# A change to a kernel

A Trainium2 kernel in Tile. Each change is traced through the code before it is run; then its result is given, and at the end why.

## The inputs

From the reference program:

~~~python
D_MODEL = 2048
BATCH = 1
SEQ = 512
DEPTH = 1
GRID_W = 64
CTX_LEN = 256
EPS = 1e-6
NEG_INF = -1e30
CONV_CH = D_MODEL // 4
CONV_K = 31
NA_HEADS = 16
NA_HD = D_MODEL // 32
NA_DIM = NA_HEADS * NA_HD
NA_KH_MAX = 8
NA_KW = 16
NA_QB = 16
NA_KB = 32
HG_HEADS = 4
HG_DK = D_MODEL // 16
HG_DV = HG_DK
HG_DIM = HG_HEADS * HG_DK
HG_CHUNK = 64
MIX_DIM = CONV_CH + NA_DIM + HG_DIM
OFF_NA = 2 * CONV_CH
OFF_HG = OFF_NA + 3 * NA_DIM
IN_DIM = OFF_HG + 5 * HG_DIM
N_GROUPS = 4
EXP_PER_GROUP = 8
N_EXPERTS = N_GROUPS * EXP_PER_GROUP
TOP_K = 2
D_EXPERT = D_MODEL // 4
MOE_BLOCK = 128
kernel_name = "hybrid_conv_natten_hgrn2_hmoe_dit"
_drawn_inputs = setup_inputs
def setup_inputs(seed: int = 0) -> dict:
    key = jax.random.key(seed)
    ks = jax.random.split(key, 26)
    f32 = jnp.float32
    D = D_MODEL
    inv = D ** -0.5
    def nrm(k, shape, s):
        return jax.random.normal(k, shape, f32) * s
    return {
        "x": nrm(ks[0], (BATCH, SEQ, D), 1.0),
        "c": nrm(ks[1], (BATCH, D), 1.0),
        "ctx": nrm(ks[2], (BATCH, CTX_LEN, D), 1.0),
        "c_ctx": nrm(ks[3], (D,), 1.0),
        "w_ada": nrm(ks[4], (DEPTH, D, 6 * D), 0.5 * inv),
        "b_ada": nrm(ks[5], (DEPTH, 6 * D), 0.02),
        "g_mix": 1.0 + nrm(ks[6], (DEPTH, D), 0.02),
        "g_ffn": 1.0 + nrm(ks[7], (DEPTH, D), 0.02),
        "w_in": nrm(ks[8], (DEPTH, D, IN_DIM), inv),
        "conv_w": nrm(ks[9], (DEPTH, CONV_K, CONV_CH), CONV_K ** -0.5),
        "conv_b": nrm(ks[10], (DEPTH, CONV_CH), 0.02),
        "conv_ln_g": 1.0 + nrm(ks[11], (DEPTH, CONV_CH), 0.02),
        "conv_ln_b": nrm(ks[12], (DEPTH, CONV_CH), 0.02),
        "na_rpb": nrm(ks[13], (DEPTH, NA_HEADS, 2 * NA_KH_MAX - 1, 2 * NA_KW - 1), 0.1),
        "hgrn_lb": nrm(ks[14], (DEPTH, 2, HG_DIM), 0.5),
        "hgrn_norm_g": 1.0 + nrm(ks[15], (DEPTH, HG_DIM), 0.02),
        "w_out": nrm(ks[16], (DEPTH, MIX_DIM, D), MIX_DIM ** -0.5),
        "w_router_group": nrm(ks[17], (DEPTH, D, N_GROUPS), inv),
        "b_router_group": nrm(ks[18], (DEPTH, N_GROUPS), 0.01),
        "w_router_expert": nrm(ks[19], (DEPTH, D, N_EXPERTS), inv),
        "b_router_expert": nrm(ks[20], (DEPTH, N_EXPERTS), 0.01),
        "w_exp_gate": nrm(ks[21], (DEPTH, N_EXPERTS, D, D_EXPERT), inv),
        "w_exp_up": nrm(ks[22], (DEPTH, N_EXPERTS, D, D_EXPERT), inv),
        "w_exp_down": nrm(ks[23], (DEPTH, N_EXPERTS, D_EXPERT, D), D_EXPERT ** -0.5),
        "g_final": 1.0 + nrm(ks[24], (D,), 0.02),
    }
def setup_inputs(seed=0):
    import zlib
    import numpy as np
    out = dict(_drawn_inputs(seed))
    spreads = {}
    factors = {'ctx': 2.679,
     'b_ada': 2.992,
     'g_mix': 8.0,
     'g_ffn': 4.912,
     'conv_b': 33.758,
     'conv_ln_g': 24.355,
     'conv_ln_b': 23.146,
     'na_rpb': 8.0,
     'hgrn_norm_g': 8.0,
     'b_router_group': 7.736,
     'b_router_expert': 8.0,
     'g_final': 8.318}
    for name, (base, spread) in spreads.items():
        noise = np.random.default_rng([zlib.crc32(name.encode()), seed]).standard_normal(out[name].shape)
        drawn = base * np.exp(spread * noise) if base else spread * noise
        out[name] = jnp.asarray(drawn.astype(out[name].dtype))
    for name, factor in factors.items():
        out[name] = (out[name] * factor).astype(out[name].dtype)
    return out
~~~

## The kernel

This version passes the check below. Parts that the changes do not touch are left out, as marked.

~~~python
from collections import deque
from contextlib import ExitStack
import concourse.bass as bass
import concourse.tile as tile
from concourse import mybir
from concourse._compat import with_exitstack
F32 = mybir.dt.float32
F32R = mybir.dt.float32r
BF16 = mybir.dt.bfloat16
U8 = mybir.dt.uint8
AF = mybir.ActivationFunctionType
ALU = mybir.AluOpType
AX = mybir.AxisListType
PSUM = bass.MemoryType.PSUM
P = 128
D = 2048
KT = D // P
T = 512
L = 256
# ... lines 20 to 24 left out
NE = 32
NL = 4 + NE
# ... lines 27 to 38 left out
STEPS = (0, 3, 3, 2, 2, 1, 1, 1, 1, 1, 1, 0, 0)
# ... lines 40 to 44 left out
def hybrid_block_kernel(ctx: ExitStack, tc: tile.TileContext, I, out):
# ... lines 46 to 48 left out
    const = ctx.enter_context(tc.tile_pool(name="const", bufs=1))
# ... lines 50 to 52 left out
    def bank(name):
        return psum.tile([P, 512], F32, name=name, tag="bg")
    s_work, s_x = (ctx.enter_context(ExitStack()) for _ in range(2))
    slab = ctx.enter_context(tc.tile_pool(name="slab", bufs=1))
    work = s_work.enter_context(tc.tile_pool(name="work", bufs=1))
    xpool = s_x.enter_context(tc.tile_pool(name="xpool", bufs=1, side="right"))
    vec = work.tile([P, I["vec"].shape[1]], F32, name="vec")
    nc.sync.dma_start(vec, I["vec"])
    cf = const.tile([P, 256], F32, name="cf")
    nc.sync.dma_start(cf, I["cf"])
    onesc = work.tile([P, P], F32, name="onesc")
    nc.gpsimd.memset(onesc, 1.0 / 512)
    ident = cf[:, 0:128]
# ... lines 66 to 79 left out
    mods = const.tile([P, 6, KT, 2], F32, name="mods")
# ... lines 81 to 98 left out
    def split(w, n=512, scale=None):
        wh, wl = split_tiles(n)
        if scale:
            nc.scalar.mul(wh, w, scale)
            nc.vector.scalar_tensor_tensor(wl, w, scale, wh.bitcast(F32), op0=ALU.mult, op1=ALU.subtract)
        else:
            nc.scalar.copy(wh, w)
            nc.vector.tensor_sub(wl, w, wh.bitcast(F32))
        return wh, wl
    cs = work.tile([P, KT, 32], F32, name="cs", tag="bias", bufs=2)
    nc.gpsimd.memset(cs, 0.0)
    nc.vector.tensor_copy(cs[:, :, 0:2], sc)
    xs = []
    for k in range(KT):
        x_t = t2(f"x{k}")
        nc.sync.dma_start(x_t, I["xT"][k])
        xs.append(x_t)
    seq = deque()
# ... lines 117 to 119 left out
    def head_load():
        n, k, q = seq.popleft()
        if n == "st":
            w = raw("w_st")
            nc.sync.dma_start(w[:, 0:384], I["w_st"][k, q])
        else:
# ... lines 126 to 131 left out
            nc.sync.dma_start(w, I["w_ada1"][k, :, 2 * q:2 * q + 2])
        here[n, k, q] = w
    def head_get(*key):
        while seq and (len(here) < AHEAD or key not in here):
            head_load()
        return here.pop(key)
    ss = bank("ss")
    for k in range(KT):
        sq = t2("sq")
        nc.scalar.activation(sq, xs[k], AF.Square)
        if k % 4 == 0:
            acc0 = sq
        else:
            nc.vector.tensor_add(acc0, acc0, sq)
# ... lines 146 to 149 left out
    def head_mm(k, q, acc):
        w = head_get("ada", k, q)
        for i in range(2):
            kt = 2 * q + i
            g = kt % 4
            nc.tensor.matmul(acc[32 * g:32 * g + 32, 0:256], cs[:, kt, :], w[:, 256 * i:256 * i + 256],
                             start=kt < 4, stop=kt >= KT - 4, tile_position=(0, 32 * g))
    def head_mods(k, a_s):
        pm = bank("pm")
# ... lines 159 to 162 left out
        nc.vector.tensor_scalar(mods[:, 1, k, :], pm[:, 2:4], b_ada[:, k:k + 1], None, op0=ALU.add)
        nc.vector.tensor_scalar(mods[:, 0, k, :], t, g_mix[:, k:k + 1], None, op0=ALU.mult)
    def modulated(k):
        x_t, a, b = xs[k], mods[:, 0, k, 0:1], mods[:, 1, k, 0:1]
        nc.scalar.activation(xh[:, k, 0:T], x_t, AF.Identity, bias=b, scale=a)
# ... lines 168 to 177 left out
    def start_products(k):
        units_ = []
        for u in range(NSTART):
            if k == 0:
                ps0[u] = (mmbank if u < 4 else bank)(f"p_start{u}")
            wh, wl = wst[k, u // 3]
            sl = slice(128 * (u % 3), 128 * (u % 3) + 128)
            units_.append((ps0[u], wh[:, sl], wl[:, sl]))
# ... lines 186 to 191 left out
    def run(q, n):
        for _ in range(min(n, len(q))):
            q.popleft()()
# ... lines 195 to 200 left out
    def head_rows(k):
        acc = bank("acc")
        for q in range(8):
            head_mm(k, q, acc)
        a_s = t1("a_s")
        nc.scalar.copy(a_s, acc[:, 0:256])
        return a_s
    def head_tile(k):
        nc.vector.tensor_mul(xs[k], xs[k], rstd)
        for half in range(2):
            wst[k, half] = split(head_get("st", k, half)[:, 0:384], 384)
# ... lines 212 to 221 left out
    def context():
        acc = None
        for j, x_t in enumerate(xcs):
            sq = t2("sq", shape=[P, 2, L])
            nc.scalar.activation(sq, x_t, AF.Square)
            if j:
                nc.gpsimd.tensor_tensor(acc, acc, sq, op=ALU.add)
            else:
                acc = sq
# ... lines 231 to 234 left out
        ssc = bank("ssc")
        for j in range(2):
            nc.tensor.matmul(ssc[:, 0:L], ones, acc[:, j], start=j == 0, stop=j == 1)
# ... lines 238 to 245 left out
        rows = r[:, None, :].to_broadcast([P, 2, L])
        for j in range(LEAD + 8):
            if j < 8:
                nc.gpsimd.tensor_tensor(xcs[j], xcs[j], rows, op=ALU.mult)
            j -= LEAD
            if j < 0:
                continue
            for i in range(2):
                k, x_t = 2 * j + i, xcs[j][:, i]
                nc.scalar.activation(x_t, x_t, AF.Identity, bias=mods[:, 1, k, 1:2], scale=mods[:, 0, k, 1:2])
            h, l = (t[:, 2 * j:2 * j + 2, T:S] for t in (xh, xl))
            nc.scalar.copy(h, xcs[j])
# ... lines 258 to 261 left out
    for v in range(3):
        m = t1("cm")
        nc.sync.dma_start(m, I["cmask"][:, v])
        nc.gpsimd.tensor_copy(cmask[:, v], m)
    for v in range(0, 8, 4):
        m = t2("lm", shape=[P, 4, P])
        nc.sync.dma_start(m, I["lmask"][:, v:v + 4])
# ... lines 269 to 274 left out
    taps = deque()
    stages = deque()
    mod_ops, late_ops = deque(), deque()
    def step(n=1):
        cost, rest = 0.0, []
        for _ in range(n):
            while stages:
                try:
                    y = next(stages[0])
                    cost += y if isinstance(y, float) else LEVEL if callable(y) else STEP
                    if callable(y):
                        rest.append(y)
                    break
                except StopIteration:
                    stages.popleft()
        return cost, rest
    def rest_of_mods():
        loads = deque()
        def load(j, kt):
            w = raw("w_ada2")
            nc.sync.dma_start(w, I["w_ada2"][j, :, kt])
            loads.append(w)
# ... lines 297 to 299 left out
        def one(j, kt):
# ... lines 301 to 304 left out
            if kt == 0:
                accs[j] = t2("m_acc") if j < 12 else ob["pool"].tile([P, 512], F32, name="m_acc", tag="m_acc", bufs=2)
                nc.vector.tensor_scalar(accs[j], loads.popleft(), s, None, op0=ALU.mult)
            else:
                nc.vector.scalar_tensor_tensor(accs[j], loads.popleft(), s, accs[j],
                                               op0=ALU.mult, op1=ALU.add)
        def total(j):
            a = accs.pop(j)
            sums = bank("sums")
            for i in range(4):
                nc.tensor.matmul(sums[32 * i:32 * i + 32, 0:128], ones[:, 0:32], a[:, cc(i)], start=True, stop=True,
                                 tile_position=(0, 32 * i))
            rows = t1("rows", shape=[P, 128]) if j < 12 else ob["pool"].tile([P, 128], F32, name="rows", tag="rows")
            nc.scalar.copy(rows, sums[:, 0:128])
            yield
            pm = bank("pm")
            nc.tensor.matmul(pm[:, 0:4], rows, strips if j < 12 else lastc[:, 2 * KT:], start=True, stop=True)
            cols = small("cols", 4) if j < 12 else ob["pool"].tile([P, 4], F32, name="cols", tag="cols")
            nc.scalar.copy(cols, pm[:, 0:4])
            yield
            which, k0 = j // 4, 4 * (j % 4)
            m = mods[:, 2 + which, k0:k0 + 4, 0]
# ... lines 327 to 334 left out
        mod_ops.append(first)
        sums = None
        for j, kt in seq:
            ops = mod_ops if j < 12 else late_ops
            ops.append(lambda j=j, kt=kt: one(j, kt))
            if j % 12 and kt in SUMS:
                ops.append(sums)
# ... lines 342 to 345 left out
    def conv_in(j, pa_, pg):
        hp = t2("hp")
        nc.scalar.activation(hp, pg, AF.Sigmoid)
        nc.vector.tensor_mul(hp, pa_, hp)
        mix[j] = t2(f"mix{j}")
        def tap(k):
# ... lines 352 to 355 left out
            o, i = slice(max(0, -d), T - max(0, d)), slice(max(0, d), T - max(0, -d))
            nc.vector.scalar_tensor_tensor(mix[j][:, o], hp[:, i], conv_w[:, j, k:k + 1], mix[j][:, o],
                                           op0=ALU.mult, op1=ALU.add)
        for k in [CK // 2] + [k for k in range(CK) if k != CK // 2]:
            taps.append(lambda k=k: tap(k))
    def conv_norm(calm):
# ... lines 362 to 366 left out
        pmu, mu = bank("mu"), t2("cmu")
        nc.tensor.matmul(pmu, onesc, tot, start=True, stop=True)
        nc.scalar.copy(mu, pmu)
        yield
        sqs = []
        for j in range(4):
            nc.vector.tensor_tensor(mix[j], mix[j], mu, op=ALU.subtract)
            sqs.append(t2("csq"))
            nc.scalar.activation(sqs[j], mix[j], AF.Square)
            yield
        for j in range(3):
            nc.gpsimd.tensor_tensor(sqs[0], sqs[0], sqs[j + 1], op=ALU.add)
        yield
        yield
        var = bank("var")
        nc.tensor.matmul(var, onesc, sqs[0], start=True, stop=True)
        v, r = t2("rs_v"), t2("rs_r")
        nc.scalar.copy(v, var)
# ... lines 385 to 395 left out
        while not calm():
            yield
        for j in range(4):
            nc.scalar.activation(mix[j], mix[j], AF.Silu, bias=ln_b[:, j:j + 1], scale=ln_g[:, j:j + 1])
    def chunks(t):
        return t.rearrange("p (c t) -> p c t", t=P)
    def cc(c):
        return slice(128 * c, 128 * c + 128)
# ... lines 404 to 421 left out
    def copy_in(ps):
        v, vc = t2("iv"), t1("ivc")
        nc.scalar.copy(v, ps[0])
        nc.scalar.copy(vc, ps[1][:, 0:L])
# ... lines 426 to 430 left out
    def hgrn(h, z, vals, q, g):
# ... lines 432 to 436 left out
        A = t2("A")
# ... lines 438 to 462 left out
        def products(b, keys, queries, other=0):
            for c in range(4):
                for j in range(2):
                    s_, t_ = 128 * c + 64 * j, 128 * c + 64 * (j ^ other)
                    nc.tensor.matmul(b[64 * j:64 * j + 64, t_:t_ + 64], keys[:, s_:s_ + 64], queries[:, t_:t_ + 64],
                                     start=True, stop=True, tile_position=(0, 64 * j))
        def quarter(t, j, i):
            return t[64 * j:64 * j + 64, :, 64 * i:64 * i + 64]
        def take(b, l):
            for j in range(2):
                if l == 6:
                    nc.scalar.copy(quarter(chunks(A), j, 1 - j), quarter(chunks(b), j, 1 - j))
                    continue
                mk = quarter(lmask, j, j)[:, l:l + 1].to_broadcast([64, 4, 64])
                to, new = quarter(chunks(A), j, j), quarter(chunks(b), j, j)
                if l == 0:
                    nc.vector.tensor_tensor(to, new, mk, op=ALU.mult)
                else:
                    nc.vector.copy_predicated(to, mk, new)
        def level_mm(l):
            b = lv[l] = bank("lv")
# ... lines 484 to 486 left out
        b0, b1 = bank("vt0"), bank("vt1")
        for c in range(4):
            nc.tensor.transpose(b0[:, cc(c)], iv[:, cc(c)], ident)
        for c in range(2):
            nc.tensor.transpose(b1[:, cc(c)], ivc[:, cc(c)], ident)
        yield level(0)
        v, vc = t2("vtok"), t1("vtokc")
        nc.scalar.copy(v, b0)
        nc.scalar.copy(vc, b1[:, 0:L])
# ... lines 496 to 512 left out
        bt = [bank("kt0"), bank("kt1"), bank("ktc")]
        ktl = [t2("ktl0"), t2("ktl1"), t2("ktlc")]
        for d in range(2):
            for c in order[d][:3]:
                nc.tensor.transpose(bt[d][:, cc(c)], kh[d][:, cc(c)], ident)
            for c in range(2):
                nc.tensor.transpose(bt[2][:, cc(2 * d + c)], z[d][2][:, cc(c)], ident)
        yield
        nc.scalar.copy(ktl[0][:, 0:384], bt[0][:, 0:384])
        nc.vector.tensor_copy(ktl[1][:, 128:512], bt[1][:, 128:512])
        nc.scalar.copy(ktl[2], bt[2])
        pd = bank("pdiag")
        products(pd, ks[0], q)
        yield
        take(pd, 7)
        ps = bank("ps")
# ... lines 529 to 531 left out
        S_ = []
        for d in range(2):
            S_.append(work.tile([P, P], F32, name="S0", tag="st", bufs=4))
            nc.vector.tensor_copy(S_[d], ps[:, cc(d)])
        yield
        o = bank("o")
        for n in range(4):
            if n < 3:
                ps = bank("ps")
# ... lines 541 to 557 left out
        sq = t2("osq")
        nc.scalar.activation(sq, o, AF.Square)
        yield
        ms = bank("ms")
        nc.tensor.matmul(ms, ones, sq, start=True, stop=True)
# ... lines 563 to 578 left out
    def bias_of(h):
        run_ = t1("run", shape=[P, RUN])
        src = I["rpb"]
# ... lines 582 to 585 left out
        B = work.tile([P, 4, 256], F32, name="bias", tag="bias", bufs=2)
# ... lines 587 to 594 left out
    HALF = (slice(0, 64), slice(64, 128))
    def keys_in(ps):
        kx = [work.tile([P, S], F32R, name="kx", tag="kx", bufs=4) for _ in range(2)]
        kl, klc = t2("kl", F32R), t1("klc", F32R)
        for h, hs in enumerate(HALF):
            nc.scalar.copy(units(kx[h][hs, 0:T]), by_unit(ps[0][hs]))
            nc.scalar.copy(kx[h][hs, T:S], ps[1][hs, 0:L])
            nc.vector.tensor_tensor(units(kl[hs]), by_unit(ps[0][hs]), units(kx[h][hs, 0:T].bitcast(F32)), op=ALU.subtract)
            nc.vector.tensor_tensor(klc[hs], ps[1][hs, 0:L], kx[h][hs, T:S].bitcast(F32), op=ALU.subtract)
        for h, hs in enumerate(HALF):
            nc.gpsimd.dma_start(kx[h][HALF[1 - h], 0:T], kl[hs])
            nc.gpsimd.dma_start(kx[h][HALF[1 - h], T:S], klc[hs])
        return kx
    def values_in(ps):
        t, c = t2("vT"), t1("vC")
        nc.scalar.copy(units(t), by_unit(ps[0]))
        nc.scalar.copy(c, ps[1][:, 0:L])
        return t, c
    def queries_in(ps):
        qx = [t2(f"qx{h}", F32R) for h in range(2)]
        ql = t2("ql", F32R)
        for h, hs in enumerate(HALF):
            nc.scalar.copy(units(qx[h][hs]), by_unit(ps[0][hs]))
            nc.gpsimd.dma_start(qx[h][HALF[1 - h]], qx[h][hs])
            nc.vector.tensor_tensor(units(ql[hs]), by_unit(ps[0][hs]), units(qx[h][hs].bitcast(F32)), op=ALU.subtract)
        return qx, ql
    def attention(p, kx, vv, qq):
        vT, vC = vv
        b = [bank(f"vt{i}") for i in range(3)]
        srcs = [vT[:, 64 * u:64 * u + 128] for u in range(7)] + [vC[:, 0:128], vC[:, 128:256]]
        for i, s_ in enumerate(srcs):
            nc.tensor.transpose(b[i // 4][:, cc(i % 4)], s_, ident)
        bias = [bias_of(2 * p + h) for h in range(2)]
# ... lines 628 to 630 left out
        nc.scalar.copy(vb_, b[1])
        nc.vector.tensor_copy(vx, b[2][:, 0:128])
        vtile = [(va_, vb_, vx)[i // 4][:, cc(i % 4)] for i in range(9)]
        while "q" not in qq:
# ... lines 635 to 640 left out
        for n in range(7):
            j = n - 3
            if j >= 0:
                if o is None:
                    o = bank("o")
                for t in range(4):
                    vt = vtile[U0[j] + 2 * t] if t < 2 else vtile[5 + t]
                    for h, hs in enumerate(HALF):
                        nc.tensor.matmul(o[hs, cc(j)], vt[:, hs], ptS[j, h][:, cc(t)], start=t == 0, stop=t == 3,
                                         tile_position=(0, 64 * h))
            j = n - 1
            if 0 <= j < 4:
                for h in range(2):
                    rs = small("rs")
                    nc.vector.reciprocal(rs, sums[j, h])
                    nc.scalar.mul(sS[j, h], sS[j, h], rs)
            if n < 4:
                u = 64 * U0[n]
                scs = [bank("sc") for _ in HALF]
                for h in range(2):
                    nc.tensor.matmul(scs[h], qx[h][:, cc(n)], pair_of(kx[h], u, T), start=True, stop=False)
                for h, hs in enumerate(HALF):
                    nc.tensor.matmul(scs[h], ql[hs, cc(n)], pair_of(kx[h][hs], u, T), start=False, stop=True)
                for h, s_ps in enumerate(scs):
# ... lines 665 to 667 left out
                    nc.vector.tensor_tensor_reduce(s_.rearrange("p (a b) -> p a b", a=2),
                                                   s_ps.rearrange("p (a b) -> p a b", a=2),
                                                   pair_of(bias[h], 256 * v, 768), -1.0, 3.0e38,
                                                   op0=ALU.add, op1=ALU.min, accum_out=nm)
                    nc.scalar.activation(s_, s_, AF.Exp, bias=nm, scale=-1.0, accum_out=sm)
                    sums[n, h] = sm
            j = n - 2
            if 0 <= j < 4:
                for h in range(2):
                    pt = bank("pt")
                    for t in range(4):
                        nc.tensor.transpose(pt[:, cc(t)], sS[j, h][:, cc(t)], ident)
                    x = ptS[j, h] = t2("pts")
                    if h:
                        nc.scalar.copy(x, pt)
                    else:
                        nc.vector.tensor_copy(x, pt)
# ... lines 685 to 689 left out
    jobs = deque()
    got = {}
    count = {"conv": 0, "h": 0, "p": 0}
    def finish(n, ps):
# ... lines 694 to 706 left out
        elif n == "v":
            got["qq"] = {}
            stages.append(attention(count["p"], got["k"], values_in(ps), got["qq"]))
# ... lines 710 to 712 left out
        if all(m in got for m in HEAD):
            zf, zb, i, q, g = (got.pop(m) for m in HEAD)
            stages.append(hgrn(count["h"], (zf, zb), i, q, g))
            count["h"] += 1
    ticks = deque()
    def add_tick(load, mm, scale=None):
        ticks.append((load, mm, scale))
    state = {}
    def in_unit(u):
        n = order[u][0]
        both = n in BOTH
        for q in range(KT // 4):
            def load(w, q=q):
                nc.sync.dma_start(w, I["w_in"][u - NSTART, :, 4 * q:4 * q + 4])
            def mm(wh, wl, q=q):
# ... lines 728 to 731 left out
                for i in range(4):
                    kt = 4 * q + i
                    for p, sl in ((p0, slice(0, T)),) + (((p1[:, 0:L], slice(T, S)),) if both else ()):
                        terms.append((p, wh[:, cc(i)], wl[:, cc(i)], xh[:, kt, sl], xl[:, kt, sl], kt == 0, kt == KT - 1))
                products(terms)
                if q == KT // 4 - 1:
                    ps = state["ps"]
                    jobs.append(lambda: finish(n, ps))
# ... lines 740 to 744 left out
    ob, pl = {}, {}
    TWO = (slice(0, NL), slice(64, 64 + NL))
    waiting = deque()
    def out_tile(dt, po):
        xt = ob["xt"].pop(dt)
        if dt == KT - 1:
            nc.scalar.copy(ob["logs"][0][TWO[0]], pl["log"][TWO[0]])
        nc.vector.scalar_tensor_tensor(xt, po, ga1[:, dt:dt + 1], xt, op0=ALU.mult, op1=ALU.add)
        yield
        if dt == 0:
            pl["log"] = bank("plog")
        pt = bank("xtr")
        for t in range(4):
            nc.tensor.transpose(pt[:, cc(t)], xt[:, cc(t)], ident)
        waiting.append((dt, xt))
        while waiting and (dt % 2 or dt == KT - 2):
            k, x_ = waiting.popleft()
            sl = TWO[k % 2]
# ... lines 763 to 784 stand in the diff
    banks = {}
    for dts in [range(4)] + [range(dt, dt + 1) for dt in range(4, KT - 4)] + [range(KT - 4, KT)]:
        for q in range(4):
            for dt in dts:
                def load(w, dt=dt, q=q):
                    nc.sync.dma_start(w, I["w_out"][dt, :, 4 * q:4 * q + 4])
                def mm(wh, wl, dt=dt, q=q):
                    if q == 0:
                        banks[dt] = mmbank("po")
                    po = banks[dt]
                    terms = []
                    for i in range(4):
                        m = MIX_ORDER[4 * q + i]
                        terms.append((po, wh[:, cc(i)], wl[:, cc(i)], mh[m], ml[m], q == 0 and i == 0, q == 3 and i == 3))
                    products(terms)
                    if q == 3:
                        jobs.append(lambda: stages.append(out_tile(dt, po)))
                add_tick(load, mm)
    loaded, parts = deque(), deque()
    pending = deque()
    def refill(n):
        while len(loaded) < n and pending:
            w = raw("w")
            pending.popleft()(w)
            loaded.append(w)
    def tick(beside):
        refill(3)
        if not parts:
            parts.append(split(loaded.popleft(), scale=ticks[0][2]))
            refill(3)
        load, mm, _ = ticks.popleft()
        if loaded:
            nxt = loaded.popleft()
            later = lambda: parts.append(split(nxt, scale=ticks[0][2]))
        else:
            later = lambda: None
        wh, wl = parts.popleft()
# ... lines 822 to 825 left out
    for l, _, _ in ticks:
        pending.append(l)
    refill(3)
    parts.append(split(loaded.popleft()))
    xcs = []
    for k in range(0, KT, 2):
        xcs.append(t2(f"xc{k}", shape=[P, 2, L]))
        nc.sync.dma_start(xcs[-1], I["cT"][:, k:k + 2])
# ... lines 834 to 839 left out
    def beside_in(i, n):
# ... lines 841 to 843 left out
        if n:
            cost += JOB.get(order[NSTART + (i - 1) // 4][0], 0.0)
# ... lines 846 to 858 left out
        if not taps and normed[0] is None and count["conv"] == 4 and i > 20:
            normed[0] = conv_norm(lambda: calm[0])
        elif normed[0] and i % 2 == 0:
            calm[0] = order[NSTART + i // 4][0] == "q" and i % 4 == 2
            next(normed[0], None)
    for i in range(n_in):
        tick(lambda n: beside_in(i, n))
    s_x.close()
    xres = ctx.enter_context(tc.tile_pool(name="xres", bufs=1, side="right"))
    xr = xres.tile([P, 4, D], F32, name="xr", tag="x")
    mixs = ctx.enter_context(tc.tile_pool(name="mixs", bufs=1, side="right"))
# ... lines 870 to 875 stand in the diff
            if n % 4 == 0:
                halves[q] = [four(2 * q + j, "mx", F32R) for j in range(2)]
            mh[m], ml[m] = (t[:, n % 4] for t in halves[q])
            nc.scalar.copy(mh[m], mix[m])
            (nc.gpsimd if 4 <= n < 15 else nc.vector).tensor_tensor(ml[m], mix[m], mh[m].bitcast(F32), op=ALU.subtract)
    def open_out():
        s_work.close()
        kp = ob["keep"] = ctx.enter_context(tc.tile_pool(name="keep", bufs=1))
        iota = ob["iota"] = kp.tile([P, 516], F32, name="iota")
        nc.sync.dma_start(iota, I["iota"])
        ob["ga2b"] = kp.tile([P, D], F32, name="ga2b")
        ob["g_fin"] = kp.tile([P, KT], F32, name="g_fin")
        nc.sync.dma_start(ob["g_fin"], I["g_fin"])
        ob["s_w"] = ctx.enter_context(ExitStack())
        ob["wpool"] = ob["s_w"].enter_context(tc.tile_pool(name="wpool", bufs=NW))
# ... lines 891 to 894 left out
        ob["ssq"] = p.tile([P, 4, KT], F32, name="ssq")
# ... lines 896 to 898 left out
        nc.sync.dma_start(wr, I["w_r"])
        tri = p.tile([P, P], F32, name="tri32")
        nc.sync.dma_start(tri, I["tri"])
        nc.gpsimd.tensor_copy(ob["tri"][:, 0], tri)
        ob["rev"] = p.tile([P, NL], F32, name="rev")
        nc.sync.dma_start(ob["rev"], I["rev"])
        br = p.tile([P, NL], F32, name="br")
        nc.sync.dma_start(br, I["b_r"].to_broadcast([P, NL]))
        wrs = ob["wrs"] = p.tile([P, KT, NL], F32, name="wrs")
        nc.gpsimd.tensor_tensor(wrs, wr, A2[:, :, None].to_broadcast([P, KT, NL]), op=ALU.mult)
        nc.gpsimd.tensor_tensor(wr, wr, B2[:, :, None].to_broadcast([P, KT, NL]), op=ALU.mult)
        def constant():
            ws = p.tile([P, NL], F32, name="ws")
            nc.vector.tensor_reduce(ws, wr.rearrange("p k n -> p n k"), axis=AX.X, op=ALU.add)
            yield
            pcn = bank("pcn")
            nc.tensor.matmul(pcn[:, 0:NL], ones, ws, start=True, stop=True)
# ... lines 916 to 936 stand in the diff
                add("w2", e, 0, 4, 512 * c, 256)
                for k in (0, 2):
                    add("w2", e, k, 2, 512 * c + 256, 256)
    total = len(wseq)
    wtiles, used = deque(), []
    places = deque(["w"] * NW + list(range(8)))
    until = {p: total for p in range(8)}
    until[0] = 24 + 8
    for c in range(4):
        until[1 + c] = 20 + 2 * c
    def load_weights(n=1000):
        while places and wseq and n:
            n -= 1
            at = places.popleft()
            if at not in until or total - len(wseq) < until[at]:
                nk, c, v = wseq.popleft()
                if at == "w":
                    w = ob["wpool"].tile([P, 4, 512], F32, name="w", tag="w")
                elif at == "m":
# ... lines 956 to 972 stand in the diff
            step(1)
            run(mod_ops, len(mod_ops))
            if i == 11:
                step(1000)
            split_mix(*SPLITS.get(i, ()))
            if i == 11:
                open_out()
        else:
            if i == 12:
                for dt in range(4):
                    load_xt(dt)
# ... lines 984 to 994 left out
            if i == n_out - 2:
# ... lines 996 to 999 left out
                nc.gpsimd.tensor_tensor(adder, ident[:, TWO[0]], ident[:, TWO[1]], op=ALU.add)
                ob["logs"] = logs, adder
    while taps:
# ... lines 1003 to 1012 left out
    def rsqrt4(sums, new):
        v, r = new("q_v"), new("q_r")
# ... lines 1015 to 1018 left out
    def token_parts(n, engine=nc.vector):
        c, t = n // 4, n % 4
        x_ = xr[:, t, 512 * c:512 * c + 512]
# ... lines 1022 to 1025 left out
        else:
            h, l = (slab.tile([P, 512], F32R, name="part", tag="raw", bufs=6) for _ in range(2))
        nc.scalar.copy(h, x_)
        engine.tensor_tensor(l, x_, h.bitcast(F32), op=ALU.subtract)
        return h, l
    logs, adder = ob["logs"]
    plt = bank("plt")
    for t in range(4):
        nc.tensor.matmul(plt[:, NL * t:NL * t + NL], logs[:, cc(t)], adder, start=t == 0, stop=t == 3)
    rst = keep.tile([P, 4], F32, name="rst")
    s4 = tiny("s4", [4])
    nc.vector.tensor_reduce(s4, ob["ssq"], axis=AX.X, op=ALU.add)
    rsqrt_newton(rst, *rsqrt4(s4, lambda n: tiny(n, [4])))
    table(AF.Exp)
    held = [mmbank("held") for _ in range(4)]
    ga2_ = tiny("ga2", [KT])
    def gate_rows(a, b):
        if a:
            nc.scalar.copy(ga2_[:, a:b], ga2[:, a:b])
        for k in range(a, b):
            nc.tensor.matmul(held[k // 4][:, cc(k % 4)], (ga2_ if a else ga2)[:, k:k + 1].to_broadcast([P, P]), ident,
# ... lines 1047 to 1050 left out
    for n in range(3):
        first_parts.append(token_parts(n, nc.gpsimd))
# ... lines 1053 to 1062 left out
    nc.vector.tensor_tensor(lg, plt[:, 0:4 * NL].rearrange("p (t n) -> p t n", t=4), bc(rst, NL), op=ALU.mult)
# ... lines 1064 to 1074 left out
    oh1, gh = tiny("oh1", [4, NE], pool=keep), tiny("gh", [4, 4], pool=keep)
    nc.vector.tensor_tensor(by_group(oh1), by_group(w[:, :, 4:]), over(wm), op=ALU.is_equal)
    nc.vector.tensor_tensor(gh, w[:, :, 0:4], bc(gm, 4), op=ALU.is_equal)
    rem = tiny("rem", [4, NE])
# ... lines 1079 to 1086 left out
    for q in range(2):
        nc.scalar.copy(ga2b[:, 512 * q:512 * q + 512], held[q])
    oh2 = tiny("oh2", [4, NE], pool=keep)
# ... lines 1090 to 1093 left out
    both, take = tiny("both", [4, NE]), tiny("take", [4, NE], BF16)
    nc.vector.tensor_tensor(both, oh1, oh2, op=ALU.add)
    nc.vector.tensor_tensor(by_group(take), by_group(both), over(gh), op=ALU.mult)
    pp = bank("pp")
    nc.tensor.matmul(pp[:, 0:4 * NE], ob["tri"][:, 0], take.rearrange("p t e -> p (t e)"), start=True, stop=False)
    for b in range(3):
        nc.tensor.matmul(pp[:, NE * (b + 1):4 * NE].rearrange("p (t e) -> p t e", e=NE), ob["tri"][:, 1],
                         take[:, b:b + 1].to_broadcast([P, 3 - b, NE]), start=False, stop=b == 2)
    place = keep.tile([P, 4, NE], F32, name="place")
    nc.vector.scalar_tensor_tensor(place, pp[:, 0:4 * NE].rearrange("p (t e) -> p t e", t=4), 1.0, take,
                                   op0=ALU.add, op1=ALU.mult)
    aux = keep.tile([P, 4, 1 + NE], F32, name="aux")
# ... lines 1106 to 1118 left out
    moe = s_moe.enter_context(tc.tile_pool(name="moe", bufs=1))
    places.append("m")
    turn = deque([held[0], held[1]])
    def prod():
        turn.rotate()
        return turn[0]
    def gather(g):
# ... lines 1126 to 1130 left out
        hs = []
        if g == 1:
            ob["parts"] = four(0, "parts", F32R)
        parts_ = deque(first_parts if g == 0 else [token_parts(0), token_parts(1)])
        yield oh, hs
        pgs = held[2:]
        for n in range(16):
            c, t = n // 4, n % 4
            if t == 0:
                if g == 0:
                    pgs = [bank("pg"), bank("pg")]
                pg = [pgs[i // 2][:, 256 * (i % 2):256 * (i % 2) + 256] for i in range(4)]
            if g == 0 and n < 13:
                parts_.append(token_parts(n + 3))
            now = parts_.popleft()
            for i in range(4):
                for m, y in enumerate(now):
                    nc.tensor.matmul(pg[i], y[:, cc(i)], oh[:, t], start=t == 0 and m == 0 and i % 2 == 0,
                                     stop=t == 3 and m == 1 and i % 2 == 1)
            if g and n < 14:
                parts_.append(token_parts(n + 2))
            if n == 3:
                pr = bank("pr")
                for b in range(4):
                    nc.tensor.matmul(pr[:, 0:256], rst[:, b:b + 1].to_broadcast([P, P]), oh[:, b].bitcast(F32),
                                     start=b == 0, stop=b == 3)
                norm = moe.tile([P, 256], F32, name="norm", tag="norm", bufs=1)
                nc.scalar.copy(norm, pr[:, 0:256])
            if t == 3:
# ... lines 1160 to 1171 stand in the diff
    def gather_next(g):
        nonlocal coming, slots
        coming = gather(g)
        slots = next(coming)
        steps(STEPS[0])
    def steps(n):
# ... lines 1178 to 1195 stand in the diff
        sl = 64 * (e % 4)
        gu = []
        for name in ("w1", "w3"):
            acc = prod()
# ... lines 1200 to 1212 stand in the diff
                if name == "w3" and ahead:
                    steps(STEPS[1 + c])
            gu.append(acc)
            if name == "w1":
                a = raw("act")
                nc.scalar.activation(a, acc, AF.Silu)
                if last:
                    table(AF.Sqrt)
                pa_ = bank("pa")
                for t in range(4):
                    nc.tensor.matmul(pa_[:, 0:1 + NE], oh[:, t, sl:sl + 128].bitcast(F32), aux[:, t],
                                     start=t == 0, stop=t == 3)
                tw = moe.tile([P, 2], F32, name="tw", tag="tw", bufs=2)
                nc.vector.tensor_copy(tw[:, 0:1], pa_[:, 0:1])
                for j in range(2):
                    nc.vector.tensor_copy(tw[64 * j:64 * j + 64, 1:2], pa_[64 * j:64 * j + 64, 1 + e + j:2 + e + j])
                if ahead:
                    gather_next(e // 4 + 1)
# ... lines 1231 to 1236 stand in the diff
        for f in range(4):
# ... lines 1238 to 1243 stand in the diff
            for f in range(4):
                if w is None or f - f0 == w.shape[2]:
                    w, f0 = next_w(), f
                for j in range(2):
                    nc.tensor.matmul(pd[64 * j:64 * j + 64, 0:n], at[:, 128 * f + 64 * j:128 * f + 64 * j + 64],
                                     w[:, j, f - f0], start=f == 0, stop=f == 3, tile_position=(0, 64 * j))
            return pd[:, 0:n]
        def scaled(pd, c, o, n):
# ... lines 1252 to 1266 stand in the diff
            pd = down(c, o, n)
            ys = scaled(pd, c, o, n)
            wh, wl = split_tiles(512)
            nc.scalar.copy(wh[:, 0:n], ys)
            before((0,))
            nc.vector.tensor_sub(wl[:, 0:n], ys, wh[:, 0:n].bitcast(F32))
            before((1, 2, 3))
            before = lambda ts, a=(c, o, n, (wh, wl)): combine(oht, *a, True, ts)
            if c == 0:
                gain(2, 4)
        before(range(4))
        gain(0, 2)
    gf = held
    def gain(a, b):
        for k in range(4 * a, 4 * b):
            nc.tensor.matmul(gf[k // 4][:, cc(k % 4)], ob["g_fin"][:, k:k + 1].to_broadcast([P, P]), ident, start=True, stop=True)
# ... lines 1283 to 1285 left out
    def overflow():
        far = raw("far", [P, 4, NE])
# ... lines 1288 to 1291 left out
        pn = bank("pn")
        nc.tensor.transpose(pn[0:1, 0:P], any_p, ident)
# ... lines 1294 to 1297 left out
    def gate():
        for q in (2, 3):
            nc.scalar.copy(ga2b[:, 512 * q:512 * q + 512], held[q])
    late += [gate, weights]
    ovf = overflow()
    for g in range(NE // 4):
# ... lines 1304 to 1313 left out
    final()
    s_order.close()
    s_moe.close()
    ob["s_w"].close()
    s_ov = ctx.enter_context(ExitStack())
    ov = s_ov.enter_context(tc.tile_pool(name="ov", bufs=1))
    def big(shape, name):
        return ov.tile([P] + shape, F32, name=name, tag="big", bufs=2)
    with tc.If(flag > 0):
        far = ov.tile([P, 4, NE], F32, name="far")
        nc.vector.tensor_scalar(far, place, float(CAP), None, op0=ALU.is_gt)
        nc.vector.tensor_tensor(far, far, aux[:, :, 1:], op=ALU.mult)
# ... lines 1326 to 1332 stand in the diff
                nc.scalar.activation(hT[:, k, cc(t)], pt[:, 0:P], AF.Identity, bias=B2[:, k:k + 1], scale=A2[:, k:k + 1])
        ce = ov.tile([P, 1], F32, name="ce")
        nc.vector.memset(ce, 0.0)
        with tc.For_i(0, NE, 1) as e:
            here_ = ov.tile([P, NE], F32, name="here")
            nc.vector.tensor_scalar(here_, iota[:, 0:NE], ce, None, op0=ALU.is_equal)
            nc.vector.tensor_scalar(ce, ce, 1.0, None, op0=ALU.add)
            pick = ov.tile([P, 4, NE], F32, name="pick")
            nc.vector.tensor_tensor(pick, far, here_[:, None, :].to_broadcast([P, 4, NE]), op=ALU.mult)
            we = ov.tile([P, 4], F32, name="we")
            nc.vector.tensor_reduce(we, pick, axis=AX.X, op=ALU.add)
            acts = [raw(f"oa{t}") for t in range(4)]
            for f in range(4):
                ws = []
                for src in (I["w1"], I["w3"]):
                    w = big([KT, P], "ow")
                    nc.sync.dma_start(w, src[bass.ds(e, 1)].rearrange("o (k p) n -> p (o k) n", p=P)[:, :, cc(f)])
                    ws.append(w)
                for t in range(4):
                    pb = bank("og")
                    for n, w in enumerate(ws):
# ... lines 1354 to 1358 left out
            for t in range(4):
                pt = bank("ot")
                for f in range(4):
                    nc.tensor.transpose(pt[:, cc(f)], acts[t][:, cc(f)], ident)
                nc.vector.tensor_copy(acts[t], pt)
            for c in range(4):
                w = big([4, 512], "ow2")
                nc.sync.dma_start(w, I["w2"][bass.ds(e, 1)].rearrange("o (k p) n -> p (o k) n", p=P)
                                  [:, :, 512 * c:512 * c + 512])
                for t in range(4):
                    pd = bank("od")
                    for f in range(4):
                        nc.tensor.matmul(pd, acts[t][:, cc(f)], w[:, f], start=f == 0, stop=f == 3)
                    z = raw("oz")
                    nc.vector.scalar_tensor_tensor(z, pd, we[:, t:t + 1], ga2b[:, 512 * c:512 * c + 512],
                                                   op0=ALU.mult, op1=ALU.mult)
                    x_ = xf[c][:, t]
                    nc.vector.tensor_tensor(x_, x_, z, op=ALU.add)
        for t in range(4):
            for c in range(4):
                square(t, c, xf[c][:, t])
# ... lines 1380 to 1383 left out
    for t in range(4):
        o_ = last.tile([P, D], F32, name="o", tag="o")
        for c in range(4):
            sl = slice(512 * c, 512 * c + 512)
            nc.vector.scalar_tensor_tensor(o_[:, sl], xf[c][:, t], fin[:, 3, t:t + 1], gf[c], op0=ALU.mult, op1=ALU.mult)
            if t < 2 or c % 2:
                sl = slice(512 * (c if t < 2 else c - 1), 512 * c + 512)
                nc.sync.dma_start(out[0, 128 * t:128 * t + 128, sl], o_[:, sl])
# ... lines 1392 to 1419 left out
def layout(i):
# ... lines 1421 to 1440 left out
    w = i["w_in"][0].reshape(KT, P, 52, P)[:, :, [c for _, c in order]]
# ... lines 1442 to 1446 left out
    r["w1"], r["w3"], r["w2"] = i["w_exp_gate"][0], i["w_exp_up"][0], i["w_exp_down"][0]
# ... lines 1448 to 1479 left out
~~~

## The check

Each version is built for the chip and then run in the instruction-level simulator with its race detector on. The run must end, and the outputs must be finite and agree with the reference within bounds. A version can fail by a data race, a semaphore race, a deadlock, NaN or inf, wrong values, a read of memory that it has not written, or a refusal by the build. The simulator fills memory that was never written with NaN and refuses most reads of bytes that still belong to an earlier tile. Tile gives a tile its slot at its first write; tiles of one tag take their slots in the order in which the code first writes them, while other ready work may be reordered; a deadlock over slots is found when the kernel is built.

## Change 1, to the kernel above

~~~diff
--- before.py
+++ after.py
@@ -763,22 +763,26 @@
             nc.tensor.matmul(pl["log"][sl], ob["wrs"][:, k], x_, start=k < 2, stop=k >= KT - 2,
                              tile_position=(0, sl.start))
         if dt == KT - 1:
-            rows = pt.rearrange("p (t d) -> p t d", t=4)
+            rows, to = pt.rearrange("p (t q i) -> p t i q", t=4, i=4), spread(dt)
             sqs = [ob["pool"].tile([P, P], F32, name="sq", tag="sq", bufs=4) for _ in range(4)]
             for t in (0, 1):
                 nc.scalar.activation(sqs[t], pt[:, cc(t)], AF.Square, accum_out=ob["ssq"][:, t, dt:dt + 1])
-            nc.vector.tensor_copy(xr[:, 2:4, cc(dt)], rows[:, 2:4])
             for t in (2, 3):
-                x_ = xr[:, t, cc(dt)]
-                nc.vector.tensor_tensor_reduce(sqs[t], x_, x_, 1.0, 0.0, op0=ALU.mult, op1=ALU.add,
+                nc.vector.tensor_copy(to[:, t], rows[:, t])
+            for t in (2, 3):
+                x_ = to[:, t]
+                nc.vector.tensor_tensor_reduce(sqs[t].rearrange("p (i q) -> p i q", i=4), x_, x_, 1.0, 0.0, op0=ALU.mult, op1=ALU.add,
                                                accum_out=ob["ssq"][:, t, dt:dt + 1])
             nc.scalar.copy(ob["logs"][0][TWO[1]], pl["log"][TWO[1]])
-            nc.scalar.copy(xr[:, 0:2, cc(dt)], rows[:, 0:2])
+            for t in (0, 1):
+                nc.scalar.copy(to[:, t], rows[:, t])
             return
-        nc.scalar.copy(xr[:, :, cc(dt)], pt.rearrange("p (t d) -> p t d", t=4))
+        for t in range(4):
+            nc.scalar.copy(spread(dt)[:, t], pt[:, cc(t)].rearrange("p (q i) -> p i q", i=4))
         for t in range(4):
             sq = ob["pool"].tile([P, P], F32, name="sq", tag="sq", bufs=4)
-            nc.scalar.activation(sq, xr[:, t, cc(dt)], AF.Square, accum_out=ob["ssq"][:, t, dt:dt + 1])
+            nc.scalar.activation(sq.rearrange("p (i q) -> p i q", i=4), spread(dt)[:, t], AF.Square,
+                                 accum_out=ob["ssq"][:, t, dt:dt + 1])
             if t == 1:
                 yield
         yield
@@ -870,6 +874,11 @@
     ga1, B2, A2, ga2 = (mods[:, i, :, 0] for i in (2, 3, 4, 5))
     def four(which, name, dtype=F32):
         return mixs.tile([P, 4, 512], dtype, name=name, tag=f"m{which}")
+    def spread(dt):
+        c, m = dt // 4, dt % 4
+        return xr[:, :, 512 * c:512 * c + 512].rearrange("p t (i m q) -> p t m i q", i=4, m=4)[:, :, m]
+    def in_order(x):
+        return x.rearrange("p (i q) -> p q i", i=4)
     def split_mix(*at):
         for n in at:
             q, m = n // 4, MIX_ORDER[n]
@@ -916,21 +925,35 @@
             nc.vector.tensor_tensor(cl, pcn[:, 0:NL], br, op=ALU.add)
             yield
         ob["constant"] = constant()
+        pq = bank("pq")
+        for m in range(4):
+            for i in range(4):
+                nc.tensor.matmul(pq[32 * m:32 * m + 32, 0:2 * KT].rearrange("p (w g i) -> p w g i", w=2, i=4)[:, :, :, i],
+                                 ident[:, i::4], mods[:, 3:5, m::4, 0], start=True, stop=True, tile_position=(0, 32 * m))
+        nc.vector.tensor_copy(mods[:, 3:5, :, 1], pq[:, 0:2 * KT].rearrange("p (w k) -> p w k", w=2))
     def load_xt(dt):
         xt = ob["xt"][dt] = ob["pool"].tile([P, T], F32, name="xt", tag="xt", bufs=6)
         nc.sync.dma_start(xt, I["xT"][dt])
     def rows(t, k, n):
-        return t[:, 0:2 * k * n // 512].rearrange("p a (b n) -> p (a b) n", n=n).rearrange("p (e k) n -> p e k n", e=2)
+        return t.rearrange("p a b -> p (a b)")[:, 0:2 * k * n].rearrange("p (e k n) -> p e k n", e=2, n=n)
     wseq = deque()
     def add(name, e, k, nk, o, n):
         v = I[name][e:e + 2].rearrange("e (k p) n -> p e k n", p=P)
         wseq.append((nk, n, v[:, :, k:k + nk, o:o + n]))
+    def add_run(name, e, c):
+        wseq.append((0, 0, I[name][e, 512 * c:512 * c + 512].rearrange("(p k) n -> p k n", p=P)))
     for e in range(0, NE, 2):
         for name in ("w1", "w3"):
-            for k in range(0, KT, 2):
-                add(name, e, k, 2, 0, 512)
+            for c in range(4):
+                for j in range(2):
+                    add_run(name, e + j, c)
+        if e < NE - 2:
+            for c in (0, 2):
+                for k in range(4):
+                    add("w2", e, k, 1, 512 * c, 1024)
+            continue
         for c in range(4):
-            if e < NE - 2 or c < 3:
+            if c < 3:
                 for k in (0, 2):
                     add("w2", e, k, 2, 512 * c, 512)
             else:
@@ -956,17 +979,23 @@
                     w = moe.tile([P, 4, 512], F32, name="wm", tag="wm")
                 else:
                     w = four(at, "w")
-                w = rows(w, nk, c)
-                for j in range(2):
-                    nc.sync.dma_start(w[:, j], v[:, j])
+                if nk:
+                    w = rows(w, nk, c)
+                    for j in range(2):
+                        nc.sync.dma_start(w[:, j], v[:, j])
+                else:
+                    nc.sync.dma_start(w, v)
                 wtiles.append((w, at))
-    def next_w():
+    def next_w(n=1):
         places.extend(used)
         used.clear()
         load_weights()
-        w, at = wtiles.popleft()
-        used.append(at)
-        return w
+        ws = []
+        for _ in range(n):
+            w, at = wtiles.popleft()
+            used.append(at)
+            ws.append(w)
+        return ws if n > 1 else ws[0]
     def beside_out(i, n):
         run(jobs, n)
         if i < 12:
@@ -1160,12 +1189,12 @@
                 for i in range(4):
                     k = 4 * c + i
                     h = moe.tile([P, 256], F32, name="hg", tag="hg", bufs=16)
-                    nc.vector.scalar_tensor_tensor(h, pg[i], A2[:, k:k + 1], norm, op0=ALU.mult, op1=ALU.mult)
-                    nc.scalar.activation(h, h, AF.Identity, bias=B2[:, k:k + 1])
+                    nc.vector.scalar_tensor_tensor(h, pg[i], mods[:, 4, k, 1:2], norm, op0=ALU.mult, op1=ALU.mult)
+                    nc.scalar.activation(h, h, AF.Identity, bias=mods[:, 3, k, 1:2])
                     hs.append(h)
             yield
     xf = {}
-    late = deque()
+    late, fill = deque(), deque()
     fs = keep.tile([P, 4, 5], F32, name="fs")
     def square(t, i, x):
         nc.scalar.activation(raw("fsq")[:, 0:x.shape[1]], x, AF.Square, accum_out=fs[:, t, i:i + 1])
@@ -1178,18 +1207,26 @@
         for _ in range(n):
             next(coming)
     def combine(oht, c, o, n, hl, last=False, ts=range(4)):
-        x = xf.get(c)
-        if x is None:
-            x = xr[:, :, 512 * c:512 * c + 512]
+        new = c not in xf
+        if new:
             xf[c] = four(1 + c, "xf")
         for t in ts:
             pc = bank("pc")
             for m, y in enumerate(hl):
                 nc.tensor.matmul(pc[:, 0:n], oht[:, cc(t)], y[:, 0:n], start=m == 0, stop=m == 1)
             x_ = xf[c][:, t, o:o + n]
-            nc.vector.tensor_tensor(x_, pc[:, 0:n], x[:, t, o:o + n], op=ALU.add)
+            if new:
+                natural = lambda y: y.rearrange("p (q i) -> p q i", i=4)
+                nc.vector.tensor_tensor(natural(x_), natural(pc), in_order(xr[:, t, 512 * c:512 * c + 512]), op=ALU.add)
+            else:
+                nc.vector.tensor_tensor(x_, pc[:, 0:n], x_, op=ALU.add)
             if last:
                 square(t, c + o // 256, x_)
+    def filler(ts):
+        if fill:
+            fill[0](ts)
+            if 3 in ts:
+                fill.popleft()
     def expert_pair(e, oh, hs):
         last = e == NE - 2
         ahead = e % 4 == 2 and not last
@@ -1200,13 +1237,12 @@
             for c in range(4):
                 if name == "w1" and e == 0:
                     steps(FIRST[c])
+                ws = next_w(2)
                 for k in range(4 * c, 4 * c + 4):
-                    if k % 2 == 0:
-                        w = next_w()
                     for j in range(2):
-                        nc.tensor.matmul(acc[64 * j:64 * j + 64], hs[k][:, sl + 64 * j:sl + 64 * j + 64], w[:, j, k % 2],
+                        nc.tensor.matmul(acc[64 * j:64 * j + 64], hs[k][:, sl + 64 * j:sl + 64 * j + 64], ws[j][:, k % 4],
                                          start=k == 0, stop=k == KT - 1, tile_position=(0, 64 * j))
-                while late:
+                if late:
                     late.popleft()()
                 if name == "w1" and e and e % 4 == 0:
                     steps(STEPS[10 + c] if c < 3 else 0)
@@ -1231,6 +1267,7 @@
                 oht = slab.tile([P, T], F32R, name="oht", tag="raw", bufs=6)
                 nc.vector.tensor_scalar(oht, iota[:, 0:512], tw[:, 0:1], None, op0=ALU.is_equal)
         nc.vector.tensor_mul(a, gu[1], a)
+        filler((0, 1))
         if ahead:
             steps(STEPS[5])
         pt = bank("pt")
@@ -1238,6 +1275,7 @@
             nc.tensor.transpose(pt[:, cc(f)], a[:, cc(f)], ident)
         at = slab.tile([P, 512], F32, name="at", tag="raw", bufs=6)
         nc.scalar.copy(at, pt)
+        filler((2, 3))
         def down(c, o, n):
             pd = prod()
             w, nk = None, 0
@@ -1252,15 +1290,28 @@
             ys = raw("ys")[:, 0:n]
             nc.vector.scalar_tensor_tensor(ys, pd, tw[:, 1:2], ga2b[:, 512 * c + o:512 * c + o + n], op0=ALU.mult, op1=ALU.mult)
             return ys
+        def down_two(c0):
+            pds = [prod(), prod()] if not c0 else [bank("pd"), bank("pd")]
+            for f in range(4):
+                w = next_w()
+                for pd, cs in zip(pds, (slice(0, 512), slice(512, 1024))):
+                    for j in range(2):
+                        nc.tensor.matmul(pd[64 * j:64 * j + 64], at[:, 128 * f + 64 * j:128 * f + 64 * j + 64],
+                                         w[:, j, 0, cs], start=f == 0, stop=f == 3, tile_position=(0, 64 * j))
+            return pds
         if not last:
-            for c in range(4):
-                pd = down(c, 0, 512)
+            for c0 in (0, 2):
+                pds = down_two(c0)
                 if ahead:
-                    steps(STEPS[6 + c])
+                    steps(STEPS[6 + c0] + STEPS[7 + c0])
                 while late:
                     late.popleft()()
-                hl = split(scaled(pd, c, 0, 512))
-                late.append(lambda ts=range(4), c=c, hl=hl: combine(oht, c, 0, 512, hl, ts=ts))
+                for c, pd in zip((c0, c0 + 1), pds):
+                    hl = split(scaled(pd, c, 0, 512))
+                    if c < 3:
+                        late.append(lambda c=c, hl=hl: combine(oht, c, 0, 512, hl))
+                    else:
+                        fill.append(lambda ts, hl=hl: combine(oht, 3, 0, 512, hl, ts=ts))
             return
         before = lambda ts: None
         for c, o, n in ((0, 0, 512), (1, 0, 512), (2, 0, 512), (3, 0, 256), (3, 256, 256)):
@@ -1326,7 +1377,9 @@
         hT = ov.tile([P, KT, T], F32, name="hT")
         for t in range(4):
             y = big([D], "y")
-            nc.scalar.mul(y, xr[:, t], rst[:, t:t + 1])
+            for c in range(4):
+                sl = slice(512 * c, 512 * c + 512)
+                nc.scalar.mul(y[:, sl].rearrange("p (q i) -> p q i", i=4), in_order(xr[:, t, sl]), rst[:, t:t + 1])
             for k in range(KT):
                 pt = bank("ot")
                 nc.tensor.transpose(pt[:, 0:P], y[:, cc(k)], ident)
~~~

### Trace

1. Hunks in order.
   - `out_tile`: transposed rows go into `xr` permuted through `spread`; the changed squares read the same view (`ssq`, tag `sq`).
   - `spread`, `in_order`: views only.
   - `open_out`: bank `pq` (tag `bg`), 16 matmuls, then a copy into `mods[:, 3:5, :, 1]`.
   - `rows`, `add`, `add_run`, `wseq`: w1/w3 tiles become one expert by 512 rows; w2 tiles become two experts by 128 rows by 1024 columns.
   - `load_weights`, `next_w(n)`: one or two tiles per call.
   - `gather`: scale and bias come from `mods[..., 1]`.
   - `late`, `fill`: a second deque.
   - `combine`: `new` selects between residual `xr` and `xf`; `filler` added.
   - `expert_pair`: `ws[j][:, k % 4]`, one `late` entry per `c`, filler calls, `down_two`, `fill.append` for c=3.
   - Overflow branch: `y` built through `in_order`.

2. Permutation of `xr`. `spread(dt)`, with dt=4c+m, addresses column 512c+128i+32m+q. The source `"p (q i) -> p i q"` reads feature 128dt+4q+i. With p=32m+q, position 128i+p holds feature 512c+4p+i. For dt=0, q=1, i=2: position 257, feature 6 = 4·1+2. For dt=15, q=31, i=3: position 1536+384+127=2047, feature 2047. Both agree. The squares are sums over the same elements, and out and in both have shape [128,4,32].

3. Modulation columns. `ident[:, i::4]` picks partition 4q+i, and the moving operand is `mods[:, 3:5, m::4, 0]`. Row 32m+q, column (w,g,i) gets the value at tile m+4g, partition 4q+i, which is feature 512g+4(32m+q)+i. That matches k=4g+i. Does the repeated `start=True` in one bank hurt? The Trainium skill's PSUM page says it clears bits, not data, over the bank and the written quadrants. Nothing accumulates here and the columns are disjoint, so the data stays. All 32 columns of all four quadrants are written before the copy. Mods 3 and 4 are already read by `wrs` and B2's product just above in `open_out`, so they are in place. Index 0 of the last axis is not overwritten. Closed.

4. Weight tiles. `add_run` gives row 512c+4p+k at partition p, and `hs[4c+i]` holds feature 512c+4p+i from `pg[i]`, which reads `y[:, cc(i)]`. They pair up. The queue order is c then j, and `ws = next_w(2)` takes j=0, 1. Counts per pair: 8+8+8=24, as before; the last pair's w2 still has 6+3=9. `rows` for (1,1024) uses 2·1·1024=2048 elements, exactly one tile; for (2,256) it uses 1024.

5. Do the `until` limits still hold? For slot `m1` the limit is tile index below 20. `down_two(0)` of pair 0 uses 16 to 19, and combine 0 now runs after `down_two(2)`, that is after tile 23. Combine 1 (limit 22) also runs after 23. Combine 2 (limit 24) runs after tiles 24, 25. Combine 3 (limit 26) runs after tile 39. Slot 0 (limit 32) meets `gather(1)` after w1 of pair e=2, tiles 24 to 31. Every tile in these slots has been used by then.

6. PSUM in `down_two`. For c0=0 the two `prod()` banks are the ones of w1 and w3, both read before `at` exists. For c0=2 two `bg` banks are held while the `pc` banks of combines 0 and 1 pass. The readers of `pd` are `scaled` calls, which do not depend on the `pc` results. The size of the `bg` tag stands in omitted lines; no cycle shows in the printed ones.

7. `late`: in pair 0 it holds gate and weights, now taken at c=0 and c=1 of w1, before `aux` is read in `pa_`. In later pairs it holds combine 2, taken at c=0. The gather steps regroup as STEPS[6]+STEPS[7] and STEPS[8]+STEPS[9]; the total stays 16.

8. `combine` on first use. For c=0, 1, 2 the lambda calls it with the default `ts=range(4)`. On entry `new = c not in xf` is True, `xf[c] = four(1 + c, "xf")` is made, and t=0..3 are all written from `natural(pc)` plus `in_order(xr...)`. Feature 4q+i meets position 128i+q, which is right.

9. Is c=3 the same? It goes to `fill` as `lambda ts, hl=hl: combine(oht, 3, 0, 512, hl, ts=ts)`, and the first entry comes from pair e=0. In that pair `filler((0, 1))` and `filler((2, 3))` both found `fill` empty, since they run before the down products. In pair e=2:
   - `filler((0, 1))` calls combine with ts=(0,1). `3 not in xf`, so `new` is True; `xf[3] = four(4, "xf")` is made and only `xf[3][:, 0]` and `xf[3][:, 1]` are written. `3 in ts` is false, so the entry stays.
   - `filler((2, 3))` calls the same lambda. Now 3 is in `xf`, so `new` is False. The loop takes `nc.vector.tensor_tensor(x_, pc[:, 0:n], x_, op=ALU.add)` with `x_ = xf[3][:, 2, 0:512]`, then t=3.

10. Who writes `xf[3][:, 2:4]` before that read? `xf` is filled only in `combine`; c=3 is reached only from `fill` until the last pair (e=30), and only t=0, 1 have run. No other printed line touches the tile before that read. The slot `m4` belonged earlier to an `mx` tile from `split_mix` and may then have held expert weight tiles (place 4, index below 26). So the add reads bytes of this tile that nothing wrote and that still carry an earlier tile's data. The removed code, `x = xf.get(c)` with the residual fallback, made the same decision per call, but its first call for each c always covered all four t.

11. Does scheduling change that? No order of instructions creates the missing write. The operand is fixed when the code is traced, in every build. The residual `xr[:, 2:4, 1536:2048]` is never added either, so values would be wrong too, but the read comes first.

12. Remaining places. The overflow branch restores natural order in `y` before the transposes, so A2, B2 and the `(k p)` weights match. `oht` of the previous pair lives until `filler((2, 3))`; beside it are the new `a`, `oht` and `at`, four of the six `raw` slots. Nothing else fails in the printed lines.

13. Ranking: the unwritten read of `xf[3][:, 2]` and `xf[3][:, 3]` in pair e=2 is certain on every schedule. The simulator refuses such a read, or finds NaN fill, before any output is compared. The missing residual comes second. The forecast is a failure by a read of memory not written by its own tile.

Verdict before the run: it reads memory that it has not written, or goes out of bounds (chance of passing: 3 in 100).

### Result

The version read memory that it had not written, or went out of bounds.

~~~text
RuntimeError: Attempt to read data for sbuf tensor xf_13023 (id: 2322) accessed memory that's potentially conflicting with
  - w_12608 (line 876, id: 2265)
~~~

## Trying a fix

Steps 9 and 10 found it: `xf_13023` (id 2322) is `xf[3]`, read for t=2 before any write, and `w_12608` (line 876, the tile line in `four`; id 2265) is the weight tile earlier in slot `m4`. First use must be decided per token tile.

~~~diff
--- before.py
+++ after.py
@@ -1196,4 +1196,5 @@
     xf = {}
     late, fill = deque(), deque()
+    begun = set()
     fs = keep.tile([P, 4, 5], F32, name="fs")
     def square(t, i, x):
@@ -1208,8 +1209,9 @@
             next(coming)
     def combine(oht, c, o, n, hl, last=False, ts=range(4)):
-        new = c not in xf
-        if new:
+        if c not in xf:
             xf[c] = four(1 + c, "xf")
         for t in ts:
+            new = (c, t) not in begun
+            begun.add((c, t))
             pc = bank("pc")
             for m, y in enumerate(hl):
~~~

Each of the sixteen (c, t) parts now starts from `xr` exactly once, at offset 0 with width 512, and later calls add to written data. The last pair's 256-wide calls come after all parts have begun. No tile, bank or slot is added. What remains is a value error or race that the early stop hid, in the permuted weights or the longer-lived `fill` operands; the recounted layouts agree, so a pass is likely. Chance of passing: 86 in 100.

The patched version passed the check.

The run confirms that a first-use test per (c, t) is enough for the simulator's check; the patched version was not run on a chip. The patch cures the fault: every part of `xf` starts from the residual in `xr`. It adds no wait of its own beyond the true data dependences and keeps the two-part filler and every other part of the change. No other printed entry is split on first use.

## Why change 1 failed

The deciding rule comes from the check: most reads of bytes that still belong to an earlier tile are refused, so every part of a tile that an add reads must have been written before that read. Before the change the test was made per call too, but the first call for each c covered all four t. A chip would be harmed (not run): by the code, old bytes would enter the sum and `xr[:, 2:4, 1536:2048]` would be left out.

The trace in hindsight. The forecast was right. Step 9 decided it, by calling the same lambda twice and evaluating `new` each time; step 10 found that no other line writes those parts before that read and named the weight tiles that the slot may have held, which the message bears out.

Steps 9, 10 and 13 hold. The message prints neither c nor t, so that part rests on the code.

Step 6 left the size of tag `bg` open, and step 12's "four of the six `raw` slots" rests on `raw` and `split_tiles`, whose bodies are left out. The patched version's pass shows no fault from either, in the simulator only, nor from the permutation. The second fault, the residual missing for t=2 and 3, is gone in the patched version.

To carry over. When a deferred call is split into several calls over parts of a tile, check that every part is written before it is accumulated onto. A first-use test per part, as in the patch, does that, and so does a first call that writes the whole tile. A test per tile such as `c not in xf`, beside a first call that writes only some parts, switches the later parts to accumulating onto bytes nobody wrote.
